# A change to a kernel

A Trainium2 kernel in raw Bass. Each change is traced through the code before it is run; then its result is given, and at the end why.

## The inputs

From the reference program:

~~~python
D_MODEL = 1024
BATCH = 1
SEQ = 256
DEPTH = 2
NORM_EPS = 1e-6
CONV_WIDTH = 4
DN_HEADS = 4
DN_HEAD_DIM = 128
DN_WIDTH = DN_HEADS * DN_HEAD_DIM
DN_CHUNK = 64
MB_HEADS = 4
MB_HEAD_DIM = 128
MB_WIDTH = MB_HEADS * MB_HEAD_DIM
MB_BLOCK = 256
MB_TOP_K = 3
MB_QUERY_BLOCK = 16
MB_SCALE = MB_HEAD_DIM ** -0.5
ROPE_THETA = 500000.0
ROPE_DIMS = MB_HEAD_DIM // 4
LRU_WIDTH = 512
LRU_GROUPS = 8
LRU_GROUP_DIM = LRU_WIDTH // LRU_GROUPS
LRU_C = 8.0
N_BRANCH = 3
FFN_HIDDEN = -(-8 * D_MODEL // (3 * 256)) * 256
IN_SPLIT_WIDTHS = (DN_WIDTH, DN_WIDTH, DN_WIDTH, DN_WIDTH, DN_HEADS, DN_HEADS,
                   MB_WIDTH, MB_WIDTH, MB_WIDTH, LRU_WIDTH, LRU_WIDTH, N_BRANCH * D_MODEL)
IN_COLS = sum(IN_SPLIT_WIDTHS)
kernel_name = 'hybrid_deltanet_moba_rglru_block'
~~~

The reference program's inputs, by name, type and shape:

~~~text
x: float32 [1, 256, 1024]
norm_mix: float32 [2, 1024]
w_in: float32 [2, 1024, 7688]
b_gate: float32 [2, 3072]
dn_conv: float32 [2, 4, 1536]
dn_a_log: float32 [2, 4]
dn_dt_bias: float32 [2, 4]
dn_norm: float32 [2, 128]
dn_out: float32 [2, 512, 1024]
mb_out: float32 [2, 512, 1024]
lru_conv_w: float32 [2, 4, 512]
lru_conv_b: float32 [2, 512]
lru_w_r: float32 [2, 8, 64, 64]
lru_b_r: float32 [2, 512]
lru_w_i: float32 [2, 8, 64, 64]
lru_b_i: float32 [2, 512]
lru_lambda: float32 [2, 512]
lru_out: float32 [2, 512, 1024]
w_o: float32 [2, 1024, 1024]
norm_ffn: float32 [2, 1024]
ffn_in: float32 [2, 1024, 5632]
ffn_down: float32 [2, 2816, 1024]
norm_final: float32 [1024]
~~~

## The kernel

This version passes the check below. Parts that the changes do not touch are left out, as marked.

~~~python
from contextlib import ExitStack
import numpy as np
import concourse.bass as bass
from concourse import mybir
F32 = mybir.dt.float32
F32R = mybir.dt.float32r
I32 = mybir.dt.int32
ALU = mybir.AluOpType
ACT = mybir.ActivationFunctionType
AX = mybir.AxisListType.X
P = 128
D = 1024
T = 256
L = 2
HEADS = 4
HD = 128
SUB = 64
TAPS = 4
EPS = 1e-6
FFN = 2816
KT = D // P
HALF = 1024
C_IN = 30
C_Y = 6
C_WO = 4
PAIRS = FFN // 256
C_FFN = 3 * PAIRS
CH = C_IN + C_Y + C_WO + C_FFN
NH = 2 * CH
FFN0 = C_IN + C_Y + C_WO
RING = 5
AHEAD = RING - 1
ROOT = -27.0 / 1024
MV0 = 26
CONVS, LX = (2, 3, 0, 1, 4, 5), (12, 13)
AT = {2: 4, 6: 6, 3: 8, 7: 10, 0: 12, 8: 14, 1: 16, 9: 18, 4: 20, 14: 22, 5: 24, 12: 30, 13: 32, 15: 34}
GATE0 = 36
FM = sorted(AT, key=AT.get)
CHUNK = {AT[c] // 2: c for c in FM}
TQ, TK, TV, TMQ, TMK, TMV, TLX, TLY, TZ, TG = 0, 4, 8, 12, 16, 20, 24, 28, 32, 36
NT = 60
OFF = {}
def _place(names):
    at = 0
    for name, n in names:
        OFF[name] = at
        at += n
    return at
NPAR = _place([("conv", 16 * TAPS), ("convb", 4), ("br", 4), ("bi", 4), ("lam", 4),
               ("dnorm", 1), ("alog", 4), ("dtb", 4), ("wr", 512), ("wi", 512)])
CON = {}
# ... lines 52 to 56 left out
NCON = _at
class Signal:
    def __init__(self, sem, name, known):
        self.sem, self.name = sem, name
        self.marks = known.get(name, {})
        self.n, self.new, self.layer = 0, {}, -1
    def up(self, step=None, layer=None):
        self.n += 1
        if step is not None:
            self.mark(step, layer)
        return self.sem, 1
    def mark(self, step, layer=None):
        self.new[self.layer if layer is None else layer, step] = self.n
    def at(self, layer, step):
        return self.sem, self.marks.get((layer, step), 1)
    def last(self, back=0):
        return self.sem, self.n - back
def build(nc, wstream, params, gbias, consts, norms, final, x_in, ident_in, ab_in, mixture, turned, probs, out, known):
    ctx = ExitStack()
    with ctx:
        def sb(name, shape, dt=F32):
            return ctx.enter_context(nc.sbuf_tensor(name, shape, dt))
        def sem(name):
            return ctx.enter_context(nc.semaphore(name))
# ... lines 81 to 87 left out
        bhi = sb("bhi", [P, 12, T], F32R)
        blo = sb("blo", [P, 12, T], F32R)
        con = sb("con", [P, NCON])
        ident = sb("ident", [P, P])
        par = sb("par", [P, NPAR])
        nrm = sb("nrm", [P, 2 * L * KT])
        tmp = sb("tmp", [P, 2, 2 * T])
        tmq = sb("tmq", [P, 2 * T])
        Tm = sb("Tm", [P, 8, SUB])
        Rm = sb("Rm", [P, 8, SUB])
        Rs = sb("Rs", [P, 4, SUB])
        inv = sb("inv", [P, 8, P])
        attnT = sb("attnT", [P, 8, P])
        Vb = sb("Vb", [P, 8, HD])
        Kend = sb("Kend", [P, HEADS, HD])
        small = sb("small", [P, 308])
        wab = sb("wab", [P, KT, 16], F32R)
        rab = sb("rab", [P, L, KT, 8])
        bank = [ctx.enter_context(nc.psum_tensor(f"bank{i}", [P, 512], F32)) for i in range(8)]
        loaded_raw = [sem(f"loaded_raw{i}") for i in range(RING)]
        loaded_x = [sem(f"loaded_x{i}") for i in range(2)]
        loaded_final, loaded_ident = sem("loaded_final"), sem("loaded_ident")
        loaded_gb = [sem(f"loaded_gb{i}") for i in range(2)]
        loaded_con, loaded_nrm, loaded_par, loaded_ab = (sem(n) for n in ("loaded_con", "loaded_nrm", "loaded_par", "loaded_ab"))
        stored = sem("stored")
        written_mix, loaded_mix = sem("written_mix"), sem("loaded_mix")
        written_hid, loaded_hid = sem("written_hid"), sem("loaded_hid")
        written_probs, loaded_probs = sem("written_probs"), sem("loaded_probs")
        PE = Signal(sem("tensor_done"), "pe", known)
        DV = Signal(sem("vector_done"), "dv", known)
        AC = Signal(sem("scalar_done"), "ac", known)
        PO = Signal(sem("gpsimd_done"), "po", known)
        signals = (PE, DV, AC, PO)
        block = ctx.enter_context(nc.Block())
        def c_(name, n=None, p=slice(0, P)):
            return con[p, CON[name]:CON[name] + n]
        def p_(name, i=0, n=1, p=slice(0, P)):
            return par[p, OFF[name] + i:OFF[name] + i + n]
        sm = {}
        at = 0
        for name, n in [("gcol", 8), ("bcol", 8), ("egc", 8), ("gneg", 8), ("mx", 8), ("rs", 8),
                        ("brh", 4), ("bih", 4), ("sp2", 4), ("sp4n", 4), ("nwh", 1), ("anex", 4), ("hr", 2), ("s2r", 2),
                        ("s4", 4), ("wn", 2), ("un", 2), ("v", 12), ("vabs", 12), ("e", 12), ("s", 12), ("s2", 12), ("acc", 12),
                        ("g", 8), ("ss", 2), ("nr", 2), ("ssk", 8), ("ssq", 8), ("sso", 8), ("kw", 8), ("kb", 8), ("kr", 8),
                        ("vsc", 8), ("qe", 8), ("ro", 8), ("n0", 16), ("n1", 16)]:
            sm[name] = small[:, at:at + n]
            at += n
        assert at <= 308
        def tiles(t, n, p=slice(0, P)):
            return proj[p, t:t + n, :]
        def flat(ap):
            return ap.rearrange("p a b -> p (a b)")
        def mat(t):
            return flat(tiles(t, 2)).rearrange("p (g c) -> p g c", g=8)
        def wide(t, n):
            return flat(tiles(t, n)).rearrange("p (g c) -> p g c", c=P)
        def over(ap, n):
            return ap.unsqueeze(1).broadcast_to([ap.shape[0], n, ap.shape[1]])
        def each(ap, n):
            return ap.unsqueeze(2).broadcast_to([ap.shape[0], ap.shape[1], n])
        ROT, AB, E1, NC, N01, CM, XM = 48, 44, 36, 40, 42, 44, 46
        SQJ, XS = 52, 36
        PR, PT, VTOK = 48, 54, 8
# ... lines 151 to 153 left out
        MIX, GB = 0, (16, 18)
        JUNK, FINAL, XW = 44, TZ, 8
# ... lines 156 to 159 left out
        def b3(i, g):
            return bank[i][:, :].rearrange("p (g c) -> p g c", g=g)
        def ffn_half(f):
            if f < 4:
                return "gu", 0, f
            j, r = divmod(f - 4, 6)
            if j == PAIRS - 1:
                return "dn", j, r
            return ("gu", j + 1, r) if r < 4 else ("dn", j, r - 4)
        def ffn_done(j):
            return 6 * j + 2 if j else 4
        def ffn_turned(j):
            return 6 * j + 6 if j < PAIRS - 1 else 6 * j + 3
        TH, HID = 0, 4
        LASTF = 6 * (PAIRS - 1) - 2
        LASTK = 2 * FFN0 + LASTF
        CONV_AT = tuple(AT[c] + 2 for c in CONVS)
        NM = L * NH
        def raw_of(m):
            return raw[:, m % RING, :]
        def whi_of(m):
            return whi[:, m % RING, :]
        def wlo_of(m):
            return wlo[:, m % RING, :]
        def y_bank(i):
            return 2 * (i % 2)
        def gate_bank(e, t):
            return bank[6 * (e % 2) + t]
        def gate_tiles(e, t):
            return flat(tiles(TG + 4 * e + 2 * t, 2))
        def mix_tiles(t, hf):
            return flat(tiles(MIX + 4 * t + 2 * hf, 2))
        def mix_turned(hf, i):
            return bank[i][:, :] if hf else flat(tiles(MIXT + 2 * i, 2))
        def gu_bank(j, t):
            return bank[(2 * j - 2 + t) % 3 if j else 4 + t]
        def in_bank(c):
            return bank[FM.index(c) % 2]
        def in_copied(c):
            if c in CONVS:
                return DV, ("conv", CONVS.index(c))
            if c in LX:
                return DV, ("xc", LX.index(c))
            return AC, ("in", c)
        def by_transfer(j):
            return 1 <= j < PAIRS - 1
        def hid_turned(j):
            return flat(tiles(HID + 2 * (j % 2), 2)) if by_transfer(j) else bank[3][:, :]
        def hid_count(l, j):
            return l * (PAIRS - 2) + j
        def xt_of(kt, t):
            return bank[6 + kt // 4][:, (kt % 4) * P:(kt % 4 + 1) * P] if t else bank[kt // 2][:, (kt % 2) * P:(kt % 2 + 1) * P]
        def landed(m):
            return loaded_raw[m % RING], 16 * (m // RING + 1)
        @block.sync
        def _(sp):
            def load(m):
                if m >= RING:
                    sp.wait_ge(*DV.at("w", ("lo", m - RING)))
                sp.dma_start(raw_of(m), wstream[m // 2, :, (m % 2) * HALF:(m % 2 + 1) * HALF]).then_inc(loaded_raw[m % RING], 16)
# ... lines 220 to 231 left out
            for l in range(L):
# ... lines 233 to 235 left out
                for k in range(NH):
# ... lines 237 to 261 left out
                                             flat(tiles(MIX32 + 2 * t, 2, slice(32 * a, 32 * a + 32))).rearrange("c (b r) -> c b r", r=32)).then_inc(written_mix, 16)
                        sp.wait_ge(written_mix, 128 * (l + 1))
                        sp.dma_start(tiles(MIXT, 4), mixture.rearrange("(f b) c t -> (b c) f t", f=4)).then_inc(loaded_mix, 16)
                    if l * NH + k + RING < NM:
                        load(l * NH + k + RING)
                    for e in range(6):
                        if k == (GATE0 + 5, GATE0 + 2)[e] if e < 2 else k == GATE0 + 4 * e + 1:
                            sp.wait_ge(*(DV.at(l, ("gate", e - 2, 1)) if e > 1 else PE.at(l, "o0" if e else ("vn", 1))))
                            sp.dma_start(flat(tiles(GB[e % 2], 2)), gbias[l, e]).then_inc(loaded_gb[e % 2], 16)
                    if l == L - 1 and k == 2 * FFN0:
                        sp.wait_ge(*DV.at(l, ("mixed", 3)))
                        sp.dma_start(flat(tiles(FINAL, 4)), final).then_inc(loaded_final, 16)
            for t, c in ((0, 0), (0, 1), (1, 0), (1, 1)):
                sp.wait_ge(*(DV.at(L, ("out", t)) if c else AC.at(L, ("out", t))))
                sp.dma_start(out[:, t, c * 512:(c + 1) * 512], x[:, t, c * 512:(c + 1) * 512]).then_inc(stored, 16)
            sp.wait_ge(stored, 64)
        @block.tensor
        def _(pe):
            def products(dst, wcol, m, hi, lo, first, last):
                pe.matmul(dst, whi_of(m)[:, wcol], hi, start=first, stop=False, skip_group_check=True)
                pe.matmul(dst, whi_of(m)[:, wcol], lo, start=False, stop=False, skip_group_check=True)
                return pe.matmul(dst, wlo_of(m)[:, wcol], hi, start=False, stop=last, skip_group_check=True)
            def wait_split(l, k):
                pe.wait_ge(*DV.at("w", ("lo", l * NH + k)))
            def cols(j):
                return slice(j * P, (j + 1) * P)
            def by_output(l, k, dst, start_kt):
                for i in range(4):
                    kt = start_kt + i
                    for n in range(2):
                        ins = products(dst[:, n * T:(n + 1) * T], cols(2 * i + n), l * NH + k,
                                       ahi[:, kt, :], alo[:, kt, :], kt == 0 and n == 0, kt == KT - 1)
                ins.then_inc(*PE.up(("bulk", k)))
            def y_half(l, k, base):
                br, m = (k // 2 - C_IN) % 3, l * NH + k
                for t in range(2):
                    tok = slice(t * P, (t + 1) * P)
                    for i in range(2):
                        kt, col = (k % 2) * 2 + i, slice(i * 512, (i + 1) * 512)
                        dst, hi, lo = bank[base + t][:, :], bhi[:, 4 * br + kt, tok], blo[:, 4 * br + kt, tok]
                        pe.matmul(dst, hi, whi_of(m)[:, col], start=kt == 0, stop=False, skip_group_check=True)
                        pe.matmul(dst, hi, wlo_of(m)[:, col], start=False, stop=False, skip_group_check=True)
                        ins = pe.matmul(dst, lo, whi_of(m)[:, col], start=False, stop=kt == 3, skip_group_check=True)
                ins.then_inc(*PE.up(("bulk", k)))
            def by_tokens(l, k, hi, lo, first):
                m = l * NH + k
                for t in range(2):
                    tok = slice(t * P, (t + 1) * P)
                    for c in range(2):
                        dst, col = bank[4 + 2 * t + c][:, :], slice(c * 512, (c + 1) * 512)
                        pe.matmul(dst, hi[:, tok], whi_of(m)[:, col], start=first, stop=False, skip_group_check=True)
                        pe.matmul(dst, hi[:, tok], wlo_of(m)[:, col], start=False, stop=False, skip_group_check=True)
                        ins = pe.matmul(dst, lo[:, tok], whi_of(m)[:, col], start=False, stop=False, skip_group_check=True)
                ins.then_inc(*PE.up(("bulk", k)))
            def by_tokens_last(l, k, hi, lo, between):
                for t in range(2):
                    tok = slice(t * P, (t + 1) * P)
                    for h in range(2):
                        m = l * NH + k - 1 + h
                        for c in range(2):
# ... lines 322 to 325 left out
                            if h:
                                ins.then_inc(*PE.up(("acc", k, t, c)))
                        if t == 1 and h == 0:
                            ins.then_inc(*PE.up(("bulk", k - 1)))
# ... lines 330 to 372 left out
            def turn_hidden(l, j):
                for t in range(2):
                    pe.wait_ge(*DV.at(l, ("hid", j, t)))
                    for f in range(2):
                        ins = pe.transpose(bank[3][:, f * T + t * P:f * T + (t + 1) * P],
                                           proj[:, HID + 2 * (j % 2) + t, f * P:(f + 1) * P], ident[:, :])
                ins.then_inc(*PE.up(("hT", j)))
            def turn_last(l, t):
                pe.wait_ge(*DV.at(l, ("hid", PAIRS - 1, t)))
                for f in range(2):
                    ins = pe.transpose(bank[2 + t][:, f * P:(f + 1) * P],
                                       proj[:, HID + 2 * ((PAIRS - 1) % 2) + t, f * P:(f + 1) * P], ident[:, :])
                ins.then_inc(*PE.up(("hT", PAIRS - 1, t)))
            def down_half(l, k, j, q, t):
                m, b, tok = l * NH + k, 2 * (j % 2) + q, slice(t * P, (t + 1) * P)
                for c in range(2):
                    dst, col = bank[4 + 2 * t + c][:, :], slice(c * 512, (c + 1) * 512)
                    pe.matmul(dst, bhi[:, b, tok], whi_of(m)[:, col], start=False, stop=False, skip_group_check=True)
                    pe.matmul(dst, bhi[:, b, tok], wlo_of(m)[:, col], start=False, stop=False, skip_group_check=True)
                    ins = pe.matmul(dst, blo[:, b, tok], whi_of(m)[:, col], start=False, stop=k == NH - 1, skip_group_check=True)
                    if k == NH - 1:
                        ins.then_inc(*PE.up(("acc", k, t, c)))
                return ins
            def last_group(l):
                j = PAIRS - 1
                for t in range(2):
                    i = 2 * j - 2 + t
                    pe.wait_ge(*DV.at(l, ("hid", 1 + (i - 3) // 2, (i - 3) % 2)))
                    for q in range(4):
                        if t == 0:
                            wait_split(l, LASTK + q)
                        ins = token_half(l, LASTK + q, q, t, gu_bank(j, t)[:, :])
                        if q == 3:
                            ins.then_inc(*PE.up(("gu", j, t)))
                        elif t == 1:
                            ins.then_inc(*PE.up(("bulk", LASTK + q)))
                PE.mark(("bulk", LASTK + 3))
                turn_last(l, 0)
                pe.wait_ge(*DV.at(l, ("hidden", j - 1)))
                for q in range(2):
                    wait_split(l, LASTK + 4 + q)
                    down_half(l, LASTK + 4 + q, j - 1, q, 0)
                turn_last(l, 1)
                pe.wait_ge(*DV.at(l, ("hidden", j, 0)))
                for q in range(2):
                    wait_split(l, LASTK + 6 + q)
                    down_half(l, LASTK + 6 + q, j, q, 0)
                for q in range(2):
                    down_half(l, LASTK + 4 + q, j - 1, q, 1).then_inc(*PE.up(("bulk", LASTK + 4 + q)))
                pe.wait_ge(*DV.at(l, ("hidden", j, 1)))
                down_half(l, LASTK + 6, j, 0, 1).then_inc(*PE.up(("bulk", LASTK + 6)))
                if l + 1 < L:
                    PE.layer = l + 1
                    x_transpose(l + 1, "mix", 0)
                    PE.layer = l
                down_half(l, LASTK + 7, j, 1, 1)
                PE.mark(("bulk", LASTK + 7))
            def x_transpose(l, step, t):
                for c in range(2):
                    if step == "ffn":
                        pe.wait_ge(*DV.at(l, ("ffn", "x", t, c)))
                    elif c == 0:
                        pe.wait_ge(*AC.at(l, ("xs", t)))
# ... lines 436 to 443 left out
            def token_half(l, k, q, t, dst):
                m, tok = l * NH + k, slice(t * P, (t + 1) * P)
                for n in range(2):
                    kt, col = 2 * q + n, slice(n * 512, (n + 1) * 512)
                    if k < 4:
                        pe.wait_ge(*DV.at(l, ("mix", "lo", t, kt)))
                    pe.matmul(dst, ahi[:, kt, tok], whi_of(m)[:, col], start=kt == 0, stop=False, skip_group_check=True)
                    pe.matmul(dst, ahi[:, kt, tok], wlo_of(m)[:, col], start=False, stop=False, skip_group_check=True)
                    ins = pe.matmul(dst, alo[:, kt, tok], whi_of(m)[:, col], start=False, stop=kt == KT - 1, skip_group_check=True)
                return ins
            def z_in_turns(l):
                for q, t in ((0, 0), (1, 0), (0, 1), (1, 1), (2, 0), (2, 1), (3, 0), (3, 1)):
                    if t == 0:
                        wait_split(l, q)
                    ins = token_half(l, q, q, t, bank[4 + t][:, :])
                    if q == 3:
                        ins.then_inc(*PE.up(("z", t)))
                    elif t == 1:
                        ins.then_inc(*PE.up(("bulk", q)))
                    if (q, t) == (0, 0):
                        x_transpose(l, "mix", 1)
                PE.mark(("bulk", 3))
# ... lines 466 to 478 left out
            def mv_tokens(l, k):
                q = k - MV0
                for t in range(2):
                    if q == 0 and t == 0:
                        pe.wait_ge(*DV.at(l, "attn"))
                    ins = token_half(l, k, q, t, bank[6 + t][:, :])
                    if q == 3:
                        ins.then_inc(*PE.up(("mv", t)))
                if q < 3:
                    ins.then_inc(*PE.up(("bulk", k)))
                else:
                    PE.mark(("bulk", k))
# ... lines 491 to 507 left out
            def turn_mixed(l, hf):
                for t in range(2):
                    pe.wait_ge(*DV.at(l, ("mixf", hf, t)))
                    for f in range(4):
                        ins = pe.transpose(mix_turned(hf, f // 2)[:, (f % 2) * T + t * P:(f % 2) * T + (t + 1) * P],
                                           mix_tiles(t, hf)[:, f * P:(f + 1) * P], ident[:, :])
                ins.then_inc(*PE.up(("mixT", hf)))
            def exact(dst, lhsT, rhs, start=True, stop=True):
                return pe.matmul(dst, lhsT, rhs, start=start, stop=stop, skip_group_check=True)
            def turn(b, j, src):
                return pe.transpose(b3(b + j // 4, 4)[:, j % 4, :], src, ident[:, :])
# ... lines 519 to 754 left out
        def _(act):
            def hi(m):
                act.wait_ge(*landed(m))
                if m >= RING:
                    act.wait_ge(*PE.at((m - RING) // NH, ("bulk", (m - RING) % NH)))
                act.copy(whi_of(m), raw_of(m)).then_inc(*AC.up(("hi", m), "w"))
            def square(l, t, c):
                act.activation(flat(tiles(JUNK + 4 * t + 2 * c, 2)), x[:, t, c * 512:(c + 1) * 512], ACT.Square,
                               accum_out=sm["s4"][:, 2 * t + c:2 * t + c + 1]).then_inc(*AC.up(("sq4", t, c)))
            def x_round(l, step, nidx, t, kts):
                tok = slice(t * P, (t + 1) * P)
                for kt in kts:
                    if kt % 2 == 0:
                        act.wait_ge(*PE.at(l, (step, "xT", t, kt // 4 * 2 + 1 if t else kt // 2)))
                    act.activation(ahi[:, kt, tok], xt_of(kt, t), ACT.Copy,
                                   scale=nrm[:, nidx * KT + kt:nidx * KT + kt + 1]).then_inc(*AC.up((step, "hi", t, kt // 2)))
            def x_scaled(l, t):
                act.wait_ge(*DV.at(l, ("mix", "nr", t)))
                act.activation(flat(tiles(XS + 4 * t, 2)), x[:, t, 0:512], ACT.Copy, scale=sm["nr"][:, t:t + 1]).then_inc(*AC.up(("xs", t)))
            def mix_norm_first(l):
                def squares_of(t):
                    act.wait_ge(loaded_x[t], 16)
                    square(l, t, 0)
                    square(l, t, 1)
# ... lines 779 to 805 left out
            def ffn_norm(l):
                for t in range(2):
                    x_round(l, "ffn", 2 * l + 1, t, range(KT))
                for t in range(2):
                    squares("ffn", t)
            def wab_hi(l):
                if l == 0:
                    act.wait_ge(loaded_ab, 16)
                act.copy(wab[:, :, 0:8], rab[:, l, :, :]).then_inc(*AC.up("wabh"))
            def squares(step, t):
                act.activation(flat(tiles(JUNK + 4 * t, 4)), x[:, t, :], ACT.Square,
                               accum_out=sm["ss"][:, t:t + 1]).then_inc(*AC.up((step, "sq", t)))
# ... lines 818 to 835 left out
            def side(l, k):
# ... lines 837 to 928 left out
                if k in (41, 46):
# ... lines 930 to 934 left out
                    for t in range(2, 4):
                        for a, pa in halves:
                            act.activation(proj[pa, dst + t, :], bank[3][other[a], (t - 2) * T:(t - 1) * T], ACT.Tanh,
                                           bias=sm[bias][pa, t:t + 1], scale=0.5).then_inc(*AC.up())
                    AC.mark("tanh_i" if k == 41 else "tanh_r")
                if k == 39:
                    for m in range(2):
                        if m:
                            act.wait_ge(*DV.at(l, "o1"))
                        for h in range(HEADS):
                            act.activation(wide(OJ, 4)[:, 4 * m + h, :], wide(O1, 2)[:, h, :] if m else b3(4, 4)[:, h, :], ACT.Square,
                                           accum_out=sm["sso"][:, 2 * h + m:2 * h + m + 1]).then_inc(*AC.up())
                    AC.mark("osq")
                if k == 47:
                    act.wait_ge(*AC.last())
                    for t in range(4):
                        act.activation(proj[:, A0 + t, :], proj[:, TR + t, :], ACT.Exp,
                                       bias=sm["sp4n"][:, t:t + 1], scale=sm["sp4n"][:, t:t + 1]).then_inc(*AC.up())
                if k == 48:
                    act.wait_ge(*AC.last())
                    for t in range(4):
                        act.activation(proj[:, TR + t, :], proj[:, TR + t, :], ACT.Tanh,
                                       bias=sm["sp2"][:, t:t + 1], scale=sm["sp2"][:, t:t + 1]).then_inc(*AC.up())
                    AC.mark("a0")
                if k == 44:
                    act.wait_ge(*PE.at(l, "oT"))
                    for i in range(2):
                        act.activation(flat(bhi[:, 2 * i:2 * i + 2, :]), bank[4 + i][:, :], ACT.Copy, scale=sm["nwh"]).then_inc(*AC.up(("dnhi", i)))
                if k == 51:
                    act.wait_ge(*DV.at(l, "lru_m"))
                    act.activation(tiles(TR, 4), tiles(TR, 4), ACT.Sqrt).then_inc(*AC.up("sqT"))
                if k == 54:
                    act.wait_ge(*DV.at(l, "lru_uv"))
                    act.activation(tiles(TI, 4), tiles(TLY, 4), ACT.Square).then_inc(*AC.up("y2"))
                if k == 56:
                    act.wait_ge(*DV.at(l, "gelu_in"))
                    act.activation(tiles(TI, 4), tiles(TI, 4), ACT.Tanh, scale=float(np.sqrt(2 / np.pi))).then_inc(*AC.up("gelu_t"))
                if k == 59:
                    act.wait_ge(*DV.at(l, "lru_f"))
                    act.activation(bhi[:, 8:12, :], tiles(TI, 4), ACT.Copy, scale=0.25).then_inc(*AC.up("lruhi"))
                if k > GATE0 + 4 and (k - GATE0) % 4 == 1 and (k - GATE0 - 5) // 4 < 6:
                    e = (k - GATE0 - 5) // 4
                    act.wait_ge(*DV.at(l, ("gate", e, 1)))
                    act.activation(tiles(TG + 4 * e, 4), tiles(TG + 4 * e, 4), ACT.Tanh, scale=0.5).then_inc(*AC.up(("gate", e)))
                if k in (70, 74):
                    hf = int(k == 74)
# ... lines 981 to 984 left out
                    for i in range(2):
                        q = 2 * hf + i
                        act.activation(flat(ahi[:, 2 * q:2 * q + 2, :]), mix_turned(hf, i), ACT.Copy, scale=0.5).then_inc(*AC.up(("mixhi", q)))
                if k == 2 * FFN0:
                    ffn_norm(l)
                for j in range(PAIRS):
                    if k == 2 * FFN0 + ffn_done(j):
                        if j == 0:
                            act.wait_ge(*DV.at(l, "scales"))
                        for t in range(2):
                            act.wait_ge(*PE.at(l, ("gu", j, t)))
                            act.activation(proj[:, TH + 2 * (j % 2) + t, :], gu_bank(j, t)[:, 0:256], ACT.Tanh,
                                           scale=sm["hr"][:, t:t + 1]).then_inc(*AC.up(("ftanh", j, t)))
                    if k == 2 * FFN0 + ffn_turned(j):
                        if by_transfer(j):
                            act.wait_ge(loaded_hid, 16 * hid_count(l, j))
                        else:
                            act.wait_ge(*PE.at(l, ("hT", j)))
                        act.copy(flat(bhi[:, 2 * (j % 2):2 * (j % 2) + 2, :]), hid_turned(j)).then_inc(*AC.up(("hidhi", j)))
            def last_group(l):
                j, first = PAIRS - 1, l * NH + LASTK + 4
                def tanh(t):
                    act.wait_ge(*PE.at(l, ("gu", j, t)))
                    act.activation(proj[:, TH + 2 * (j % 2) + t, :], gu_bank(j, t)[:, 0:256], ACT.Tanh,
                                   scale=sm["hr"][:, t:t + 1]).then_inc(*AC.up(("ftanh", j, t)))
                def hidhi(t):
                    act.wait_ge(*PE.at(l, ("hT", j, t)))
                    act.copy(bhi[:, 2 * (j % 2):2 * (j % 2) + 2, t * P:(t + 1) * P],
                             bank[2 + t][:, 0:2 * P].rearrange("p (f c) -> p f c", f=2)).then_inc(*AC.up(("hidhi", j, t)))
                hi(first)
                tanh(0)
                act.wait_ge(loaded_hid, 16 * hid_count(l, j - 1))
                act.copy(flat(bhi[:, 2 * ((j - 1) % 2):2 * ((j - 1) % 2) + 2, :]), hid_turned(j - 1)).then_inc(*AC.up(("hidhi", j - 1)))
                for i in (1, 2, 3):
                    hi(first + i)
                tanh(1)
                hidhi(0)
                if l + 1 < L:
                    hi(first + 4)
                hidhi(1)
# ... lines 1025 to 1030 left out
                    mix_norm(l)
                else:
                    mix_norm_first(l)
                for k in range(LASTK):
                    if k == 2 * FFN0:
                        side(l, k)
                    taps(l, k)
                    hi(l * NH + k + AHEAD)
                    if k != 2 * FFN0:
                        side(l, k)
                last_group(l)
            AC.layer = L
            for t in range(2):
                for c in range(2):
                    act.wait_ge(*DV.at(L, ("mix", "x", t, c)))
                    square(L, t, c)
                act.wait_ge(*DV.at(L, ("mix", "nr", t)))
                act.wait_ge(*DV.at(L, ("xw", t)))
                act.activation(x[:, t, 0:512], flat(tiles(XW + 2 * t, 2)), ACT.Copy,
                               scale=sm["nr"][:, t:t + 1]).then_inc(*AC.up(("out", t)))
        @block.vector
        def _(dv):
            def step(ins, name=None):
                ins.then_inc(*DV.up(name))
                return DV.n
            def settle(back=0):
                dv.wait_ge(*DV.last(back))
            def lo(m):
                dv.wait_ge(*AC.at("w", ("hi", m)))
                dv.tensor_tensor(wlo_of(m), raw_of(m), whi_of(m), ALU.subtract).then_inc(*DV.up(("lo", m), "w"))
            def rsqrt(l, src, y, n, scale, eps, done):
                w, u = sm["n0"][:, 0:n], sm["n1"][:, 0:n]
                step(dv.tensor_scalar(w if len(src.shape) == 2 else w.rearrange("p (t m) -> p t m", m=2), src, scale, eps, ALU.mult, ALU.add))
                settle()
                step(dv.tensor_scalar(y.bitcast(I32), w.bitcast(I32), -0.5, float(0x5F3759DF), ALU.mult, ALU.add))
                for i, (a, b) in enumerate((((3.0 / 8.0) ** 0.5, 15.0 / 8.0), (-0.5, 1.5))):
                    settle()
                    step(dv.scalar_tensor_tensor(out=u, in0=y, scalar=a, in1=y, op0=ALU.mult, op1=ALU.mult))
                    settle()
                    step(dv.tensor_tensor(u, u, w, ALU.mult))
                    if i == 0:
                        settle()
                        step(dv.scalar_tensor_tensor(out=u, in0=u, scalar=-1.25 / a, in1=u, op0=ALU.add, op1=ALU.mult))
                    settle()
                    step(dv.scalar_tensor_tensor(out=y, in0=u, scalar=b, in1=y, op0=ALU.add, op1=ALU.mult), done if i else None)
            def wab_lo(l):
                dv.wait_ge(*AC.at(l, "wabh"))
                step(dv.tensor_tensor(wab[:, :, 8:16], rab[:, l, :, :], wab[:, :, 0:8], ALU.subtract), "wab")
            def log1p(l, e, s, s2, acc):
                step(dv.tensor_scalar(s2, e, 2.0, None, ALU.add))
                settle()
# ... lines 1082 to 1097 left out
            def conv(l, srcs, dsts, ws, done):
                for s in (1, 2, 3):
                    for i in range(2):
                        if s > 1:
                            settle(1)
                        step(dv.scalar_tensor_tensor(out=dsts[i][:, s:T], in0=srcs[i][:, 0:T - s], scalar=par[:, ws[i] + 3 - s:ws[i] + 4 - s],
                                                     in1=dsts[i][:, s:T], op0=ALU.mult, op1=ALU.add), done)
            def x_add(l, step_name, k, t, c):
                dv.wait_ge(*PE.at(l - 1 if step_name == "mix" else l, ("acc", k, t, c)))
                cols = slice(c * 512, (c + 1) * 512)
                step(dv.tensor_tensor(x[:, t, cols], bank[4 + 2 * t + c][:, :], x[:, t, cols], ALU.add), (step_name, "x", t, c))
            def x_split(l, name, nidx, t, kts):
                tok = slice(t * P, (t + 1) * P)
                for kt in kts:
                    if kt % 2 == 0:
                        dv.wait_ge(*AC.at(l, (name, "hi", t, kt // 4 * 2 + 1 if t else kt // 2)))
                    step(dv.scalar_tensor_tensor(out=alo[:, kt, tok], in0=xt_of(kt, t), scalar=nrm[:, nidx * KT + kt:nidx * KT + kt + 1],
                                                 in1=ahi[:, kt, tok].bitcast(F32), op0=ALU.mult, op1=ALU.subtract), (name, "lo", t, kt))
            def ffn_update(l):
                x_add(l, "ffn", 2 * FFN0 - 1, 0, 0)
                x_add(l, "ffn", 2 * FFN0 - 1, 0, 1)
                x_split(l, "ffn", 2 * l + 1, 0, (0, 1))
                x_add(l, "ffn", 2 * FFN0 - 1, 1, 0)
                x_add(l, "ffn", 2 * FFN0 - 1, 1, 1)
                x_split(l, "ffn", 2 * l + 1, 0, range(2, KT))
                x_split(l, "ffn", 2 * l + 1, 1, range(KT))
            def root(l, t, order=(0, 1)):
                y, w, u = (sm[n][:, t:t + 1] for n in ("nr", "wn", "un"))
                a, b = (sm["s4"][:, 2 * t + c:2 * t + c + 1] for c in order)
                dv.wait_ge(*AC.at(l, ("sq4", t, order[0])))
                step(dv.tensor_scalar(u, a, 1.0 / D, EPS, ALU.mult, ALU.add))
                settle()
                dv.wait_ge(*AC.at(l, ("sq4", t, order[1])))
                step(dv.scalar_tensor_tensor(out=w, in0=b, scalar=1.0 / D, in1=u, op0=ALU.mult, op1=ALU.add))
                settle()
                step(dv.tensor_scalar(y.bitcast(I32), w.bitcast(I32), -0.5, float(0x5F3759DF), ALU.mult, ALU.add))
                settle()
                step(dv.scalar_tensor_tensor(out=u, in0=y, scalar=w, in1=y, op0=ALU.mult, op1=ALU.mult))
                settle()
                step(dv.scalar_tensor_tensor(out=u, in0=u, scalar=-10.0 / 3.0, in1=u, op0=ALU.add, op1=ALU.mult))
                settle()
                step(dv.scalar_tensor_tensor(out=y, in0=u, scalar=5.0, in1=y, op0=ALU.add, op1=ALU.mult))
                settle()
                step(dv.scalar_tensor_tensor(out=u, in0=y, scalar=w, in1=y, op0=ALU.mult, op1=ALU.mult))
                settle()
                step(dv.scalar_tensor_tensor(out=y, in0=u, scalar=-64.0 / 3.0, in1=y, op0=ALU.add, op1=ALU.mult), ("mix", "nr", t))
            def x_scaled(l, t):
                dv.wait_ge(*DV.at(l, ("mix", "nr", t)))
                step(dv.tensor_scalar(flat(tiles(XS + 4 * t + 2, 2)), x[:, t, 512:D], sm["nr"][:, t:t + 1], None, ALU.mult), ("xs", t))
            def mix_update_first(l):
                def split(t, *kts):
                    x_split(l, "mix", 0, t, kts)
# ... lines 1150 to 1164 left out
                def split(t, *kts):
                    x_split(l, "mix", 2 * l, t, kts)
# ... lines 1167 to 1176 left out
                lo(l * NH + 2)
                root(l, 1)
                x_scaled(l, 1)
                lo(l * NH + 3)
                split(1, *range(KT))
            def last_update():
                def weigh(t):
                    step(dv.tensor_tensor(flat(tiles(XW + 2 * t, 2)), x[:, t, 0:512], flat(tiles(FINAL, 4))[:, 0:512], ALU.mult), ("xw", t))
                def weighed(t):
                    dv.wait_ge(*DV.at(L, ("mix", "nr", t)))
                    step(dv.scalar_tensor_tensor(out=x[:, t, 512:D], in0=x[:, t, 512:D], scalar=sm["nr"][:, t:t + 1],
                                                 in1=flat(tiles(FINAL, 4))[:, 512:D], op0=ALU.mult, op1=ALU.mult), ("out", t))
                dv.wait_ge(loaded_final, 16)
                step(dv.tensor_scalar(tiles(FINAL, 4), tiles(FINAL, 4), ROOT, None, ALU.mult), "final")
                for t in range(2):
                    x_add(L, "mix", NH - 1, t, 0)
                    x_add(L, "mix", NH - 1, t, 1)
                    settle(1)
                    weigh(t)
                    root(L, t)
                    weighed(t)
            def rnorm(l, name):
                dv.wait_ge(*AC.at(l, (name, "sq", 1)))
                rsqrt(l, sm["ss"], sm["nr"], 2, 1.0 / D, EPS, (name, "nr"))
            def side(l, k):
                if k == 0:
                    wab_lo(l)
                if k == 5:
                    dv.wait_ge(loaded_par, l * 16 + 16)
                    step(dv.tensor_scalar(sm["v"][:, 0:4], p_("lam", 0, 4), -1.0, None, ALU.mult))
                    step(dv.tensor_scalar(sm["brh"], p_("br", 0, 4), 0.5, None, ALU.mult))
                    step(dv.tensor_scalar(sm["bih"], p_("bi", 0, 4), 0.5, None, ALU.mult))
                    step(dv.tensor_scalar(sm["nwh"], p_("dnorm"), 0.5, None, ALU.mult))
# ... lines 1210 to 1229 left out
                    step(dv.scalar_tensor_tensor(out=sm["acc"], in0=sm["v"], scalar=0.0, in1=sm["acc"], op0=ALU.max, op1=ALU.add))
# ... lines 1231 to 1254 left out
                if k == 15:
                    dv.wait_ge(*AC.at(l, "ssk"))
                    step(dv.tensor_scalar(sm["kw"], sm["ssk"], 4 * EPS, None, ALU.add))
                    settle()
                    step(dv.reciprocal(sm["kb"], sm["kw"]))
                    settle()
                    step(dv.tensor_tensor(sm["kb"], sm["kb"], sm["bcol"], ALU.mult), "kb")
# ... lines 1262 to 1334 left out
                    step(dv.scalar_tensor_tensor(out=sm["sso"], in0=sm["sso"], scalar=1.0 / HD, in1=sm["qe"], op0=ALU.mult, op1=ALU.add))
# ... lines 1336 to 1488 left out
                        step(dv.tensor_tensor(flat(blo[:, b, :]), hid_turned(j), flat(bhi[:, b, :]).bitcast(F32), ALU.subtract), ("hidden", j))
            HSM = UU
            def last_group(l):
                j, first = PAIRS - 1, l * NH + LASTK + 4
                def hid(t):
                    th = proj[:, TH + 2 * (j % 2) + t, :]
                    dv.wait_ge(*AC.at(l, ("ftanh", j, t)))
                    step(dv.scalar_tensor_tensor(out=th, in0=th, scalar=1.0, in1=gu_bank(j, t)[:, 0:256], op0=ALU.add, op1=ALU.mult))
                    settle()
                    step(dv.scalar_tensor_tensor(out=proj[:, HID + 2 * (j % 2) + t, :], in0=th, scalar=sm["s2r"][:, t:t + 1],
                                                 in1=gu_bank(j, t)[:, 256:512], op0=ALU.mult, op1=ALU.mult), ("hid", j, t))
                def hidden(t):
                    b, tok = slice(2 * (j % 2), 2 * (j % 2) + 2), slice(t * P, (t + 1) * P)
                    dv.wait_ge(*AC.at(l, ("hidhi", j, t)))
                    step(dv.tensor_tensor(blo[:, b, tok], bank[2 + t][:, 0:2 * P].rearrange("p (f c) -> p f c", f=2),
                                          bhi[:, b, tok].bitcast(F32), ALU.subtract), ("hidden", j, t))
                lo(first)
                hid(0)
                b = slice(2 * ((j - 1) % 2), 2 * ((j - 1) % 2) + 2)
                dv.wait_ge(*AC.at(l, ("hidhi", j - 1)))
                step(dv.tensor_tensor(flat(blo[:, b, :]), hid_turned(j - 1), flat(bhi[:, b, :]).bitcast(F32), ALU.subtract), ("hidden", j - 1))
                for i in (1, 2, 3):
                    lo(first + i)
                hid(1)
                hidden(0)
                if l + 1 < L:
                    lo(first + 4)
                hidden(1)
# ... lines 1517 to 1543 left out
        def _(po):
            for l in range(L):
                PO.layer = l
                po.wait_ge(*AC.at(l, "dif"))
                po.affine_select(wide(E1, 4), wide(E1, 4), [[0, 8], [1, P]], ALU.is_ge, -1e4, base=0, channel_multiplier=-1).then_inc(*PO.up("causal"))
        return {s.name: s.new for s in signals}
def _columns(w):
    return np.concatenate([w[:, :, 0:1536], w[:, :, 2056:4616], w[:, :, 1536:2048], w[:, :, 4616:]], axis=2)
def _constants():
    con = np.zeros((P, NCON), np.float32)
    def put(name, a):
        con[:a.shape[0], CON[name]:CON[name] + a.shape[1]] = a
    q = np.arange(P)
    put("causal", np.where(q[None, :] <= q[:, None], 0.0, -1e30).astype(np.float32))
    put("fold", np.tile(np.eye(8, dtype=np.float32), (2, 1)))
# ... lines 1559 to 1562 left out
    put("cos", np.tile(np.concatenate([cos, cos], 0), (4, 1)))
    put("sin", np.tile(np.concatenate([-sin, sin], 0), (4, 1)))
# ... lines 1565 to 1568 left out
    def level(r, c, s):
        return ((r // (2 * s) == c // (2 * s)) & (r % (2 * s) >= s) & (c % (2 * s) < s)).astype(np.float32)
# ... lines 1571 to 1573 left out
def kernel(x, norm_mix, w_in, b_gate, dn_conv, dn_a_log, dn_dt_bias, dn_norm, dn_out, mb_out,
# ... lines 1575 to 1578 left out
    A = np.asarray
# ... lines 1580 to 1607 left out
    def put(name, a):
        par[:, :a.shape[1], OFF[name]:OFF[name] + a.shape[2]] = a
    def tiled(a, n):
        return A(a).reshape(L, n, P).transpose(0, 2, 1)
# ... lines 1612 to 1636 left out
    for _ in range(3):
        nc = bacc.Bacc("TRN2", target_bir_lowering=False, num_devices=1)
        args = [nc.dram_tensor(n, a.shape, mybir.dt.from_np(a.dtype), kind="ExternalInput").ap() for n, a in arrays.items()]
        args.append(nc.dram_tensor("mixture_dram", (16, 32, T), F32, kind="Internal").ap())
        args.append(nc.dram_tensor("turned_dram", (2, 8, 32, T), F32, kind="Internal").ap())
        args.append(nc.dram_tensor("probs_dram", (4, 32, 12 * P), F32, kind="Internal").ap())
        o = nc.dram_tensor("out_dram", (P, 2, D), F32, kind="ExternalOutput").ap()
# ... lines 1644 to 1648 left out
~~~

## The check

Each version is built for the chip and then run in the instruction-level simulator with its race detector on. The run must end, and the outputs must be finite and agree with the reference within bounds. A version can fail by a data race, a semaphore race, a deadlock, NaN or inf, wrong values, a read of memory that it has not written, or a refusal by the build. The simulator fills memory that was never written with NaN and refuses most reads of bytes that still belong to an earlier tile. The race detector takes semaphore waits and drains, with what follows from them, as order. Queue order serves between TensorE's matmuls and transposes, except in the row-tile case below; on another engine it does not order a compute instruction's write after an earlier compute instruction's read, whatever the distance. It also counts as data races, when nothing orders them, two engines on one PSUM bank and 32-partition quadrant, reads included; two matmuls from different row tiles of one tiling mode into one bank and quadrant; and two Pool instructions in which different Q7 cores both read or both write the same 16 partitions, the cores being counted from each operand's start partition. A wait on an engine's compute instruction covers its earlier compute instructions. Most reads of SBUF or PSUM bytes last written under another tensor's name are refused, padding included.

## Change 1, to the kernel above

~~~diff
--- before.py
+++ after.py
@@ -100,7 +100,7 @@
         attnT = sb("attnT", [P, 8, P])
         Vb = sb("Vb", [P, 8, HD])
         Kend = sb("Kend", [P, HEADS, HD])
-        small = sb("small", [P, 308])
+        small = sb("small", [P, 312])
         wab = sb("wab", [P, KT, 16], F32R)
         rab = sb("rab", [P, L, KT, 8])
         bank = [ctx.enter_context(nc.psum_tensor(f"bank{i}", [P, 512], F32)) for i in range(8)]
@@ -128,11 +128,11 @@
         for name, n in [("gcol", 8), ("bcol", 8), ("egc", 8), ("gneg", 8), ("mx", 8), ("rs", 8),
                         ("brh", 4), ("bih", 4), ("sp2", 4), ("sp4n", 4), ("nwh", 1), ("anex", 4), ("hr", 2), ("s2r", 2),
                         ("s4", 4), ("wn", 2), ("un", 2), ("v", 12), ("vabs", 12), ("e", 12), ("s", 12), ("s2", 12), ("acc", 12),
-                        ("g", 8), ("ss", 2), ("nr", 2), ("ssk", 8), ("ssq", 8), ("sso", 8), ("kw", 8), ("kb", 8), ("kr", 8),
+                        ("g", 8), ("ss", 2), ("nr", 2), ("ssk", 8), ("ssq", 8), ("sso", 8), ("kw", 8), ("kb", 8), ("kr", 8), ("sq", 3), ("rt", 1),
                         ("vsc", 8), ("qe", 8), ("ro", 8), ("n0", 16), ("n1", 16)]:
             sm[name] = small[:, at:at + n]
             at += n
-        assert at <= 308
+        assert at <= 312
         def tiles(t, n, p=slice(0, P)):
             return proj[p, t:t + n, :]
         def flat(ap):
@@ -173,6 +173,9 @@
         TH, HID = 0, 4
         LASTF = 6 * (PAIRS - 1) - 2
         LASTK = 2 * FFN0 + LASTF
+        OUT1 = 384
+        MEAN = (2 * ROOT) ** 2 / D
+        PIECES = ((0, 512), (512, 256), (768, 256))
         CONV_AT = tuple(AT[c] + 2 for c in CONVS)
         NM = L * NH
         def raw_of(m):
@@ -271,10 +274,12 @@
                     if l == L - 1 and k == 2 * FFN0:
                         sp.wait_ge(*DV.at(l, ("mixed", 3)))
                         sp.dma_start(flat(tiles(FINAL, 4)), final).then_inc(loaded_final, 16)
-            for t, c in ((0, 0), (0, 1), (1, 0), (1, 1)):
-                sp.wait_ge(*(DV.at(L, ("out", t)) if c else AC.at(L, ("out", t))))
-                sp.dma_start(out[:, t, c * 512:(c + 1) * 512], x[:, t, c * 512:(c + 1) * 512]).then_inc(stored, 16)
-            sp.wait_ge(stored, 64)
+            sp.wait_ge(*AC.at(L, ("out", 0)))
+            sp.wait_ge(*DV.at(L, ("out", 0)))
+            sp.dma_start(out[:, 0, :], x[:, 0, :]).then_inc(stored, 16)
+            sp.wait_ge(*DV.at(L, ("out", 1)))
+            sp.dma_start(out[:, 1, OUT1:D], x[:, 1, OUT1:D]).then_inc(stored, 16)
+            sp.wait_ge(stored, 48)
         @block.tensor
         def _(pe):
             def products(dst, wcol, m, hi, lo, first, last):
@@ -393,6 +398,26 @@
                     if k == NH - 1:
                         ins.then_inc(*PE.up(("acc", k, t, c)))
                 return ins
+            def down_out(l):
+                j, tok = PAIRS - 1, slice(P, 2 * P)
+                def piece(jj, q, dst, at, n, first, last):
+                    m, b, col = l * NH + LASTK + 4 + 2 * (jj - j + 1) + q, 2 * (jj % 2) + q, slice(at, at + n)
+                    pe.matmul(dst, bhi[:, b, tok], whi_of(m)[:, col], start=first, stop=False, skip_group_check=True)
+                    pe.matmul(dst, bhi[:, b, tok], wlo_of(m)[:, col], start=False, stop=False, skip_group_check=True)
+                    return pe.matmul(dst, blo[:, b, tok], whi_of(m)[:, col], start=False, stop=last, skip_group_check=True)
+                for q in range(2):
+                    piece(j - 1, q, bank[6][:, :], 0, 512, False, False)
+                    ins = piece(j - 1, q, bank[7][:, :], 512, 512, False, q == 1)
+                ins.then_inc(*PE.up(("acc", NH - 1, 1, 3)))
+                pe.wait_ge(*DV.at(l, ("hidden", j, 1)))
+                for q in range(2):
+                    ins = piece(j, q, bank[6][:, :], 0, 512, False, q == 1)
+                ins.then_inc(*PE.up(("acc", NH - 1, 1, 0)))
+                for i in (1, 2):
+                    at, n = PIECES[i]
+                    for q in range(2):
+                        ins = piece(j, q, bank[i - 1][:, 0:n], at, n, q == 0, q == 1)
+                    ins.then_inc(*PE.up(("acc", NH - 1, 1, i)))
             def last_group(l):
                 j = PAIRS - 1
                 for t in range(2):
@@ -417,6 +442,9 @@
                 for q in range(2):
                     wait_split(l, LASTK + 6 + q)
                     down_half(l, LASTK + 6 + q, j, q, 0)
+                if l == L - 1:
+                    down_out(l)
+                    return
                 for q in range(2):
                     down_half(l, LASTK + 4 + q, j - 1, q, 1).then_inc(*PE.up(("bulk", LASTK + 4 + q)))
                 pe.wait_ge(*DV.at(l, ("hidden", j, 1)))
@@ -1040,14 +1068,25 @@
                         side(l, k)
                 last_group(l)
             AC.layer = L
-            for t in range(2):
-                for c in range(2):
-                    act.wait_ge(*DV.at(L, ("mix", "x", t, c)))
-                    square(L, t, c)
-                act.wait_ge(*DV.at(L, ("mix", "nr", t)))
-                act.wait_ge(*DV.at(L, ("xw", t)))
-                act.activation(x[:, t, 0:512], flat(tiles(XW + 2 * t, 2)), ACT.Copy,
-                               scale=sm["nr"][:, t:t + 1]).then_inc(*AC.up(("out", t)))
+            for c in range(2):
+                act.wait_ge(*DV.at(L, ("mix", "x", 0, c)))
+                square(L, 0, c)
+            act.wait_ge(*AC.at(L, ("sq4", 0, 0)))
+            act.activation(sm["rt"], sm["s4"][:, 0:1], ACT.Sqrt).then_inc(*AC.up())
+            act.wait_ge(*DV.at(L, ("mix", "nr", 0)))
+            act.wait_ge(*DV.at(L, ("xw", 0)))
+            act.activation(x[:, 0, 0:512], flat(tiles(XW, 2)), ACT.Copy, scale=sm["nr"][:, 0:1]).then_inc(*AC.up(("out", 0)))
+            for i, (at, n) in enumerate(PIECES):
+                act.wait_ge(*DV.at(L, ("mix", "x", 1, i)))
+                act.activation(flat(tiles(JUNK + 4, 4))[:, at:at + n], x[:, 1, at:at + n], ACT.Square,
+                               accum_out=sm["sq"][:, i:i + 1]).then_inc(*AC.up(("sq1", i)))
+            act.wait_ge(*AC.at(L, ("sq1", 2)))
+            act.wait_ge(*DV.at(L, "mean"))
+            act.activation(sm["rt"], sm["sq"][:, 2:3], ACT.Sqrt, bias=sm["un"][:, 1:2], scale=MEAN).then_inc(*AC.up("root"))
+            act.wait_ge(*DV.at(L, ("mix", "nr", 1)))
+            act.activation(x[:, 1, 0:OUT1], flat(tiles(XW + 4, 4))[:, 0:OUT1], ACT.Copy, scale=sm["nr"][:, 1:2]).then_inc(*AC.up(("out", 1)))
+            act.wait_ge(*AC.at(L, ("out", 1)))
+            act.dma_start(out[:, 1, 0:OUT1], x[:, 1, 0:OUT1]).then_inc(stored, 16)
         @block.vector
         def _(dv):
             def step(ins, name=None):
@@ -1186,15 +1225,48 @@
                     dv.wait_ge(*DV.at(L, ("mix", "nr", t)))
                     step(dv.scalar_tensor_tensor(out=x[:, t, 512:D], in0=x[:, t, 512:D], scalar=sm["nr"][:, t:t + 1],
                                                  in1=flat(tiles(FINAL, 4))[:, 512:D], op0=ALU.mult, op1=ALU.mult), ("out", t))
+                fin = flat(tiles(FINAL, 4))
+                y, w, u, r = sm["nr"][:, 1:2], sm["wn"][:, 1:2], sm["un"][:, 1:2], sm["n0"][:, 0:1]
+                def x_piece(i):
+                    at, n = PIECES[i]
+                    dv.wait_ge(*PE.at(L - 1, ("acc", NH - 1, 1, i)))
+                    step(dv.tensor_tensor(x[:, 1, at:at + n], bank[(6, 0, 1)[i]][:, 0:n], x[:, 1, at:at + n], ALU.add), ("mix", "x", 1, i))
+                def weigh_piece(i):
+                    at, n = PIECES[i]
+                    dv.wait_ge(*DV.at(L, ("mix", "x", 1, i)))
+                    step(dv.tensor_tensor(flat(tiles(XW + 4, 4))[:, at:at + n], x[:, 1, at:at + n], fin[:, at:at + n], ALU.mult), ("xw", i + 1))
                 dv.wait_ge(loaded_final, 16)
                 step(dv.tensor_scalar(tiles(FINAL, 4), tiles(FINAL, 4), ROOT, None, ALU.mult), "final")
-                for t in range(2):
-                    x_add(L, "mix", NH - 1, t, 0)
-                    x_add(L, "mix", NH - 1, t, 1)
-                    settle(1)
-                    weigh(t)
-                    root(L, t)
-                    weighed(t)
+                x_add(L, "mix", NH - 1, 0, 0)
+                x_add(L, "mix", NH - 1, 0, 1)
+                settle(1)
+                weigh(0)
+                root(L, 0)
+                weighed(0)
+                dv.wait_ge(*PE.at(L - 1, ("acc", NH - 1, 1, 3)))
+                step(dv.tensor_tensor(x[:, 1, 512:D], bank[7][:, :], x[:, 1, 512:D], ALU.add))
+                settle()
+                x_piece(0)
+                weigh_piece(0)
+                dv.wait_ge(*AC.at(L, ("sq1", 0)))
+                step(dv.tensor_scalar(u, sm["sq"][:, 0:1], MEAN, EPS * D * MEAN, ALU.mult, ALU.add))
+                x_piece(1)
+                x_piece(2)
+                dv.wait_ge(*AC.at(L, ("sq1", 1)))
+                step(dv.scalar_tensor_tensor(out=u, in0=sm["sq"][:, 1:2], scalar=MEAN, in1=u, op0=ALU.mult, op1=ALU.add), "mean")
+                weigh_piece(1)
+                dv.wait_ge(*AC.at(L, ("sq1", 2)))
+                dv.wait_ge(*DV.at(L, "mean"))
+                step(dv.scalar_tensor_tensor(out=w, in0=sm["sq"][:, 2:3], scalar=MEAN, in1=u, op0=ALU.mult, op1=ALU.add))
+                weigh_piece(2)
+                dv.wait_ge(*AC.at(L, "root"))
+                step(dv.reciprocal(y, sm["rt"]))
+                settle()
+                step(dv.scalar_tensor_tensor(out=r, in0=y, scalar=w, in1=y, op0=ALU.mult, op1=ALU.mult))
+                settle()
+                step(dv.scalar_tensor_tensor(out=y, in0=r, scalar=-3.0, in1=y, op0=ALU.add, op1=ALU.mult), ("mix", "nr", 1))
+                settle()
+                step(dv.tensor_scalar(x[:, 1, OUT1:D], flat(tiles(XW + 4, 4))[:, OUT1:D], y, None, ALU.mult), ("out", 1))
             def rnorm(l, name):
                 dv.wait_ge(*AC.at(l, (name, "sq", 1)))
                 rsqrt(l, sm["ss"], sm["nr"], 2, 1.0 / D, EPS, (name, "nr"))
~~~

### Trace

1. The hunks, in order.
 - `small` grows from 308 to 312 columns. The `sm` list gains `sq` (3) and `rt` (1), and the assert follows.
 - Constants `OUT1 = 384`, `MEAN` and `PIECES` are added.
 - The sync queue's four output stores become two, with `stored` awaited at 48.
 - `down_out` is added on the tensor queue (banks 6, 7, 0, 1; marks `("acc", NH-1, 1, 0..3)`). `last_group` returns through it for the last layer.
 - The scalar tail is rewritten: squares in pieces, two Sqrt instructions, a `x[:, 1, 0:384]` write and a DMA of its own.
 - The vector tail is rewritten for token tile 1 with `x_piece`, `weigh_piece`, `"mean"`, a reciprocal and one Newton step.

2. Columns of `small`. The first six names take 48, then 16 gives 64, `nwh` 65, `anex` 69, `hr`/`s2r` 73, `s4` 77, `wn`/`un` 81. Six twelves give 153, `g` 161, `ss`/`nr` 165, six eights 213, three eights 237, `n0`/`n1` 269. With the new 4 the total is 273, below 312. The tensor grows by 16 bytes a partition; the declarations at lines 81 to 87 are left out, so no total is formed.

3. Weight indices in `piece`. `C_FFN = 33`, so `NH = 2*FFN0 + 66`; `LASTF = 58`, so `LASTK + 7 = NH - 1`. For `jj = 9` the half is `LASTK + 4 + q` and `b = 2 + q`. For `jj = 10` it is `LASTK + 6 + q` and `b = q`. Both equal what `down_half` used. The t = 0 pass already ran `wait_split` on all four halves, and `("hidden", 9)` was awaited. The j = 10 pieces come after `pe.wait_ge(*DV.at(l, ("hidden", j, 1)))`.

4. Are all contributions summed once? Bank 6 receives columns 0:512 from groups 9 and 10. Bank 7 receives 512:1024 from group 9 only. Group 10's columns 512:768 go to bank 0 and 768:1024 to bank 1, each with start on q = 0 only. The vector queue adds bank 7 to `x[:, 1, 512:D]`, then `bank[(6, 0, 1)[i]][:, 0:n]` for the three pieces. Each term is counted once.

5. Do banks 0 and 1 still hold something needed? `gu_bank(10, t)` is `(18 + t) % 3`, hence banks 0 and 1: the same banks. Their readers are the scalar `tanh(t)` and the vector `hid(t)`. `hid(1)` waits `ftanh` and precedes `hidden(1)` on the vector queue, and the tensor queue waits `("hidden", 10, 1)` before writing bank 0. A wait on an engine's compute instruction covers its earlier compute instructions, so both reads are over. `turn_last` uses banks 2 and 3, which `down_out` leaves alone. The start flag clears a whole bank's bits, as the Trainium skill's PSUM page says, but no other group is open in banks 0 or 1.

6. Could two engines meet in one bank? The vector add from bank 7 waits mark 3, placed on bank 7's last matmul; the tensor queue then writes 6, 0 and 1. The reads of 6, 0 and 1 wait marks 0, 1 and 2, each set after the bank's final matmul. Tile 0's adds read banks 4 and 5, finished before `down_out`. No overlap remains.

7. Missing `bulk` marks. `down_out` sets none for `LASTK+4..7`. `hi(m)` waits on `m - RING`; the greatest m is `NM - 1`, so the greatest awaited half is `NH - 6 = LASTK + 2`. That mark and the one for `LASTK+3` are still set. Nothing falls back on the default value 1.

8. Vector tail, read after write. `x[:, 1, 512:D]` is added from bank 7, then `settle()`. `x_piece(0)` writes 0:512 and `weigh_piece(0)` waits that mark. `u` is written with no settle, then two pieces run and u is read at `"mean"`. Is that read ordered? It follows `dv.wait_ge(*AC.at(L, ("sq1", 1)))`. The scalar square 1 waited `("mix", "x", 1, 1)`, a vector count later than u's write. The chain orders it.

9. `w` reads u after waiting `"mean"`. `weigh_piece(1)` and `(2)` wait their own x marks. `reciprocal(y, rt)` waits `"root"`, and a settle follows; it covers w as well. `r` is settled, then y, then the final multiplication, by which time all of `XW+4` is settled. `r` lies in `n0` column 0, written before it is read.

10. Scalar tail. The first Sqrt into `rt` reads `s4[:, 0:1]` after waiting `sq4`; its value is not used. The second Sqrt rewrites `rt` after waiting `("sq1", 2)`, a later scalar count, so the two writes are ordered. Its bias `un[:, 1:2]` is the `"mean"` result, and the vector queue never rewrites it. Its input `sq[:, 2:3]` is awaited too. Bias as a `[P,1]` operand and an immediate scale are legal forms.

11. Writes over earlier reads. The scalar write to `x[:, 1, 0:384]` must follow its own square of piece 0, covered by the `("sq1", 2)` wait, and the vector read in `weigh_piece(0)`, covered by the wait on `nr 1`. The vector write to `x[:, 1, 384:D]` must follow all three squares: `"root"` is later than them. Its own weigh reads are covered by the settles. The two write ranges meet at 384 without overlap. For tile 0, `root(L, 0)` waits both `sq4` marks before `nr 0`, so both in-place writes follow the squares.

12. Scratch. The t = 1 junk is tiles 48 to 51, as before. `XW + 4` is tiles 12 to 15, formerly 10 and 11 for tile 1. In the tail printed, FINAL is 32 to 35, TH/HID are 0 to 7 and XW tile 0 is 8 and 9, so none collides. Could an older access to 12 to 15 be open? The value of `MIX32` is left out. Its DMA reads end at `written_mix` 128*(l+1), which gates the `loaded_mix` transfer that itself precedes the FFN. The mixture consumed before `ffn` therefore puts them behind the tail; the printed FFN accesses avoid these tiles.

13. Values. `w` is `4*ROOT²*(mean + EPS)`, since `EPS*D*MEAN` equals `4*ROOT²*EPS`. y0 = 1/sqrt(w), r is about 1, and `(r - 3)*y` is about -2/sqrt(w) = -1/(|ROOT|·rms). XW carries the negative ROOT through FINAL, so the product is `x*weight/rms` with a plus sign. The Trainium skill's ScalarE page warns about Sqrt and a measured 58 ULP; the Newton step on w squares that error away.

14. Progress. The vector queue waits `sq1 0`; before that square the scalar tail waits only for the two x marks of tile 0, its own first `sq4`, `nr 0`, `xw 0` and x piece 0, all issued earlier. Pieces 1 and 2 are issued before `sq1 1` is awaited. `"root"` needs `"mean"`, issued before. `down_out` waits on nothing from the tail. No cycle.

15. Stores. The sync queue stores tile 0 after both `out 0` marks and 384:D of tile 1 after the vector `out 1`. The scalar queue stores 0:384 after its own `out 1`. Each gives 16 and the wait is at 48, the full total, so no subset of increments can meet it. The DRAM ranges are disjoint.

16. Weighing. Marks and counts agree and every new operand has a writer. The riskiest new access is the matmul into banks 0 and 1, which held the gate products; `pe.wait_ge(*DV.at(l, ("hidden", j, 1)))` closes it. What risk remains lies in tiles 12 to 15 through left-out lines. The forecast is that the version passes.

Verdict before the run: it passes the check (chance of passing: 89 in 100).

### Result

The version passed the check.

## Why change 1 passed

A near version failed with a data race:

~~~text
PsumBankConflict: PSUM bank conflict (core 0): DVE READ(bank7) and the earlier PE WRITE(bank7) both use PSUM bank 7, partitions 0-31, and nothing orders them: the earlier instruction is PE instruction #4913 and engine DVE is only synchronized with PE instructions through #4910.
Prior Instruction I-6433 :  PE Matmult out=[dt.float32@bank7_set+256:[[512, 128], [1, 256]]] in=[dt.float32r@whi_set+1792:[[5120, 128], [1, 256]], dt.float32r@blo_set+384:[[3072, 128], [1, 128]]] start_tensor_calc=False stop_tensor_calc=True tile_size=(128, 128) tile_position=(0, 0)  update:S[tensor_done]++1
[cut]
~~~

From that version to this one (the hunks that bear on the fault; one other is left out):

~~~diff
--- before.py
+++ after.py
@@ -401,13 +401,22 @@
             def down_out(l):
                 j, tok = PAIRS - 1, slice(P, 2 * P)
-                for i, at, n, qs in ((0, 0, 512, (0, 1)), (1, 512, 512, (0,)), (1, 512, 256, (1,)), (2, 768, 256, (1,))):
-                    for q in qs:
-                        m, b, col = l * NH + LASTK + 6 + q, 2 * (j % 2) + q, slice(at, at + n)
-                        dst = bank[6 + at // 512][:, at % 512:at % 512 + n]
-                        pe.matmul(dst, bhi[:, b, tok], whi_of(m)[:, col], start=False, stop=False, skip_group_check=True)
-                        pe.matmul(dst, bhi[:, b, tok], wlo_of(m)[:, col], start=False, stop=False, skip_group_check=True)
-                        ins = pe.matmul(dst, blo[:, b, tok], whi_of(m)[:, col], start=False, stop=q == 1, skip_group_check=True)
-                    if q:
-                        ins.then_inc(*PE.up(("acc", NH - 1, 1, i)))
+                def piece(jj, q, dst, at, n, first, last):
+                    m, b, col = l * NH + LASTK + 4 + 2 * (jj - j + 1) + q, 2 * (jj % 2) + q, slice(at, at + n)
+                    pe.matmul(dst, bhi[:, b, tok], whi_of(m)[:, col], start=first, stop=False, skip_group_check=True)
+                    pe.matmul(dst, bhi[:, b, tok], wlo_of(m)[:, col], start=False, stop=False, skip_group_check=True)
+                    return pe.matmul(dst, blo[:, b, tok], whi_of(m)[:, col], start=False, stop=last, skip_group_check=True)
+                for q in range(2):
+                    piece(j - 1, q, bank[6][:, :], 0, 512, False, False)
+                    ins = piece(j - 1, q, bank[7][:, :], 512, 512, False, q == 1)
+                ins.then_inc(*PE.up(("acc", NH - 1, 1, 3)))
+                pe.wait_ge(*DV.at(l, ("hidden", j, 1)))
+                for q in range(2):
+                    ins = piece(j, q, bank[6][:, :], 0, 512, False, q == 1)
+                ins.then_inc(*PE.up(("acc", NH - 1, 1, 0)))
+                for i in (1, 2):
+                    at, n = PIECES[i]
+                    for q in range(2):
+                        ins = piece(j, q, bank[i - 1][:, 0:n], at, n, q == 0, q == 1)
+                    ins.then_inc(*PE.up(("acc", NH - 1, 1, i)))
             def last_group(l):
                 j = PAIRS - 1
@@ -1222,5 +1231,5 @@
                     at, n = PIECES[i]
                     dv.wait_ge(*PE.at(L - 1, ("acc", NH - 1, 1, i)))
-                    step(dv.tensor_tensor(x[:, 1, at:at + n], bank[6 + at // 512][:, at % 512:at % 512 + n], x[:, 1, at:at + n], ALU.add), ("mix", "x", 1, i))
+                    step(dv.tensor_tensor(x[:, 1, at:at + n], bank[(6, 0, 1)[i]][:, 0:n], x[:, 1, at:at + n], ALU.add), ("mix", "x", 1, i))
                 def weigh_piece(i):
                     at, n = PIECES[i]
@@ -1235,4 +1244,7 @@
                 root(L, 0)
                 weighed(0)
+                dv.wait_ge(*PE.at(L - 1, ("acc", NH - 1, 1, 3)))
+                step(dv.tensor_tensor(x[:, 1, 512:D], bank[7][:, :], x[:, 1, 512:D], ALU.add))
+                settle()
                 x_piece(0)
                 weigh_piece(0)
~~~

Column half 512:1024 of token tile 1 is the tight place: the vector queue reads its sums in pieces while the tensor queue is still computing later ones. In the near version both pieces of the last group landed in bank 7. `("acc", NH - 1, 1, 1)` was raised after columns 512:768, then three more matmuls wrote 768:1024 into the same bank.

The message fits. PE #4913 writes `bank7_set+256`, 256 wide. The vector engine is synchronized only through #4910, three matmuls earlier. The reader is likely `x_piece(1)`, which waited on mark 1. The columns are disjoint, but the rule in the message and on the PSUM page counts bank and quadrant, not address.

Here `down_out` finishes bank 7 with group `j - 1` and marks it with `ins.then_inc(*PE.up(("acc", NH - 1, 1, 3)))`. The vector add from `bank[7][:, :]` waits on that mark, and no later matmul writes bank 7. Columns 512:1024 of group `j` go to `bank[i - 1][:, 0:n]`, banks 0 and 1, one piece per bank (its columns 0:512 stay in bank 6), and `bank[(6, 0, 1)[i]][:, 0:n]` reads each after its own mark.

Reusing banks 0 and 1 is safe because `pe.wait_ge(*DV.at(l, ("hidden", j, 1)))` comes after their last gate readers, `tanh(1)` and `hid(1)`.

On a chip. No chip run of this version is shown, and a pass in the simulator leaves that open.

The trace in hindsight. The forecast was right. Step 6 decided it by matching every bank read with a mark on that bank's last matmul; step 5 closed the reuse of banks 0 and 1.

Step 6 is false in "Tile 0's adds read banks 4 and 5, finished before `down_out`": only the matmuls into 4 and 5 are earlier. The adds may run beside `down_out`, and are safe because it writes only 6, 7, 0 and 1.

Step 4's "from group 9 only" is false for bank 7's contents: `start=False` adds group 9 to the earlier sums; it holds only for what `down_out` adds.

Step 12 rested on left-out lines for `MIX32` and older uses of tiles 12 to 15; the clean run settles that doubt in the simulator.

To carry over. When a PSUM result is handed over in pieces so that a reader can start early, check that no matmul after a piece's mark writes the same bank and quadrant, even in other columns, unless the tensor queue first waits for that reader. Where pieces move to reused banks, check that the writer waits for the last readers of the old contents.
